# A change to a kernel

A Trainium2 kernel in raw Bass. Each change is traced through the code before it is run; then its result is given, and at the end why.

## The inputs

From the reference program:

~~~python
D_MODEL = 1024
BATCH = 1
SEQ = 256
DEPTH = 2
DEC_BATCH = 1
DEC_SEQ = 32
PAST_LEN = 512
CHUNK = 64
HEAD_DIM = 64
A_HEADS = 4
IDX_HEADS = 8
IDX_DIM = 32
TOPK_MAX = 256
B_GROUPS = 4
B_CHUNK = 128
C_HEADS = 4
D_HEADS = 4
BRANCH_WIDTH = 4 * HEAD_DIM
N_BRANCH = 4
D_FF = 2816
CONV_W = 3
Q_BLOCK = 128
ROPE_THETA = 10000.0
EPS = 1e-6
F_BIAS_INIT = 2.0
IN_SIZES = (A_HEADS * HEAD_DIM, A_HEADS * HEAD_DIM, A_HEADS * HEAD_DIM,
            IDX_HEADS * IDX_DIM, IDX_DIM, IDX_HEADS,
            B_GROUPS * HEAD_DIM, B_GROUPS * HEAD_DIM,
            C_HEADS * HEAD_DIM, C_HEADS * HEAD_DIM, C_HEADS * HEAD_DIM, C_HEADS,
            D_HEADS * HEAD_DIM, D_HEADS * HEAD_DIM, D_HEADS * HEAD_DIM)
IN_COLS = sum(IN_SIZES)
kernel_name = 'hybrid_streaming_encoder_step'
~~~

The reference program's inputs, by name, type and shape:

~~~text
x_prompt: float32 [1, 256, 1024]
x_sample: float32 [1, 32, 1024]
cache_a_k: float32 [2, 1, 512, 4, 64]
cache_a_v: float32 [2, 1, 512, 4, 64]
cache_a_kidx: float32 [2, 1, 512, 32]
cache_c_k: float32 [2, 1, 512, 4, 64]
cache_c_v: float32 [2, 1, 512, 4, 64]
cache_c_logf: float32 [2, 1, 512, 4]
cache_d_k: float32 [2, 1, 512, 4, 64]
cache_d_v: float32 [2, 1, 512, 4, 64]
state_ffn_conv: float32 [2, 1, 2, 5632]
c_prompt: float32 [1, 1024]
c_sample: float32 [1, 1024]
norm1_g: float32 [2, 1024]
norm2_g: float32 [2, 1024]
w_mod: float32 [2, 1024, 6144]
b_mod: float32 [2, 6144]
w_in: float32 [2, 1024, 3116]
f_bias: float32 [2, 4]
lnv_g: float32 [2, 256]
lnv_b: float32 [2, 256]
w_spatial: float32 [2, 4, 128, 128]
b_spatial: float32 [2, 4, 128]
w_branch: float32 [2, 4, 256, 1024]
w_gate: float32 [2, 1024, 4096]
b_gate: float32 [2, 4096]
w_out: float32 [2, 1024, 1024]
w_up: float32 [2, 1024, 5632]
w_conv: float32 [2, 3, 5632]
b_conv: float32 [2, 5632]
w_down: float32 [2, 2816, 1024]
final_g: float32 [1024]
~~~

## The kernel

This version passes the check below. Parts that the changes do not touch are left out, as marked.

~~~python
from contextlib import ExitStack
import concourse.bass as bass
from concourse import mybir
F32 = mybir.dt.float32
F32R = mybir.dt.float32r
ALU = mybir.AluOpType
ACT = mybir.ActivationFunctionType
X = mybir.AxisListType.X
P = 128
DM = 1024
DEPTH = 2
TP, TS = 256, 32
T = TP + TS
PAST = 512
# ... lines 15 to 19 left out
KT = DM // P
FT = FF // P
# ... lines 22 to 28 left out
NIN = 26
# ... lines 30 to 34 left out
MOD_BANK = 5
FROW, WROW = 0, 32
F_AT, W_AT = 64, 96
PIECE = 1024
NMOD = 48
MOD_A = 16
# ... lines 41 to 46 stand in the diff
DOWN_SPLIT = (8, 7, 7)
BR_BANKS = (2, 3, 4, 6, 7)
IN_CHUNKS = ((0, 1), (1, 3), (3, 5), (5, 7), (7, 8), (8, 8))
UP_CHUNKS = ((0, 2), (2, 5), (5, 8))
# ... lines 51 to 82 left out
def parts_of(q):
    if q >= S_OUT:
        return [(("piece", NMOD + q + 1), 0, KT, 0)]
# ... lines 86 to 100 left out
def mod_step(n):
    return 8 + 2 * n + (n >= MOD_B_PAIRS)
NSPLIT = Q_DOWN + KT * 3
NPIECE = NMOD + NSPLIT
NSTEP = NSPLIT - 1
RING = 4
# ... lines 107 to 126 left out
V_BS = V_FB + 1
NVEC = V_BS + 2 * P
M_MOD, M_G1, M_G2, NMV = 0, NMOD, NMOD + KT, NMOD + 2 * KT
N_PROJ_STORES = 10
# ... lines 131 to 137 stand in the diff
        def place(name, shape, dt, at=None):
            size = 4
            for n in shape[1:]:
                size *= n
            size = (size + 31) // 32 * 32
            off = top[0] if at is None else at
            if at is None:
                top[0] = off + size
                assert top[0] <= 224 * 1024 - 64, (name, top[0])
            return nc.alloc_sbuf_tensor_at(name, shape, dt, offset=off), off, size
        base = (nc.sbuf_base + 31) // 32 * 32
        top[0] = base
        raw, _, _ = place("raw", [P, RING, PIECE], F32)
        whi, _, _ = place("whi", [P, RING, PIECE], F32R)
        wlo, _, _ = place("wlo", [P, RING, PIECE], F32R)
        cst, _, _ = place("cst", [P, NCONST], F32)
        vec, _, _ = place("vec", [P, NVEC], F32)
        x, _, _ = place("x", [P, KT, T], F32)
        work, work_at, _ = place("work", [P, KT, T], F32)
        hh, _, _ = place("hh", [P, KT, CC], F32R)
        hl, _, _ = place("hl", [P, KT, CC], F32R)
        oh, _, _ = place("oh", [P, KT, CC], F32R)
        ol, _, _ = place("ol", [P, KT, CC], F32R)
        proj, proj_at, proj_n = place("proj", [P, NIN, T], F32)
        gates, gates_at, gates_n = place("gates", [P, 4 * KT, T], F32)
        kvk, kv_at, _ = place("kvk", [P, 2, PAST], F32)
        kvv, _, _ = place("kvv", [P, 4, 2 * P], F32)
        mraw, _, _ = place("mraw", [P, 2, PIECE], F32)
        kix, kix_at, _ = place("kix", [P, PAST], F32)
        wsp, wsp_at, _ = place("wsp", [P, 4, P], F32)
        mod_rows, _, _ = place("mod_rows", [P, 4 * P], F32, at=wsp_at)
        first, _, n = place("first", [P, MOD_A, PIECE], F32, at=proj_at)
# ... lines 170 to 176 stand in the diff
        at = [gates_at]
        def scratch(name, shape):
            t, off, n = place(name, shape, F32, at=at[0])
            at[0] += n
            assert at[0] <= gates_at + gates_n, name
# ... lines 182 to 186 left out
        sums_m, _, n = place("merged", [P, KT, T], F32, at=merged_at)
        assert n <= at[0] - merged_at
# ... lines 189 to 191 left out
        fl8 = scratch("fl8", [P, 2, T])
        fcum = scratch("fcum", [P, TP + PAST + TS])[0:8]
        fr8 = scratch("fr8", [P, TP + PAST + TS])
        gb_at = at[0]
# ... lines 196 to 201 stand in the diff
        cpad, _, _ = place("cpad", [P, 32 * (KT + 1)], F32)
        sel, _, _ = place("sel", [P, 32], F32)
        quarters, _, _ = place("quarters", [P, 4], F32)
        w_rows, _, _ = place("w_rows", [P, 2, TS], F32)
        positive, _, n = place("positive", [P, 2, PAST + TS], F32, at=work_at)
        assert n <= KT * T * 4
        mod, _, _ = place("mod", [P, NMOD, 2], F32)
        mvec, _, _ = place("mvec", [P, DEPTH * NMV], F32)
        norm_a, _, _ = place("norm_a", [P, 2, KT, 2], F32)
        d_new, _, _ = place("d_new", [TS, 2, P], F32, at=kix_at)
        tail, _, _ = place("tail", [P, 2 * FT, 2, 2], F32)
# ... lines 213 to 218 stand in the diff
        def sem(name):
            return ctx.enter_context(nc.semaphore(name))
        per_layer = {}
        def signal(name, n):
            per_layer[name] = n
            return sem(name)
        raw_loaded = [sem(f"raw_loaded{s}") for s in range(RING)]
        bank_free = [sem(f"bank_free{b}") for b in range(2)]
        TILES2 = (DOWN_TILE + KT) // 2
        start_loaded = sem("start_loaded")
        consts_loaded = sem("consts_loaded")
        y_stored = sem("y_stored")
# ... lines 231 to 237 left out
        first_loaded = [sem(f"first_loaded{i}") for i in range(MOD_A_PAIRS)]
        scale_known = sem("scale_known")
        first_gap = sem("first_gap")
        c_loaded, x_loaded = sem("c_loaded"), sem("x_loaded")
        mod_loaded = signal("mod_loaded", 2 * 16 * MOD_PAIRS)
        mod_read = signal("mod_read", MOD_PAIRS)
        hi_ready = signal("hi_ready", NSTEP)
        lo_ready = signal("lo_ready", NSTEP)
        piece_done = signal("piece_done", NSTEP + 24)
        rows_taken = signal("rows_taken", 2)
        rows_turned = signal("rows_turned", 2)
# ... lines 249 to 256 left out
        hl_ready = signal("hl_ready", 2 * KT)
# ... lines 258 to 324 left out
        convolved = signal("convolved", 2 * FT)
        silued = signal("silued", FT)
        product_ready = signal("product_ready", FT)
        fah_ready = signal("fah_ready", FT)
# ... lines 329 to 334 stand in the diff
        start_at["squares_added"] = KT
        start_at.update(mod_read=MOD_A_PAIRS, rows_taken=2, rows_turned=2, mod_ready=2, uh_ready=KT, ul_ready=KT)
        settled = sem("settled")
        def upto(l, signal, k=None):
            n = per_layer[signal.name]
            return l * n + ((n if k is None else k) + start_at.get(signal.name, 0))
        def taken(l, tiles):
            return l * TILES2 + (tiles + 1)
        def slot_for(l, piece):
            return (l * NSTEP + piece) % RING
        def loaded(l, piece, more=0):
# ... lines 346 to 352 stand in the diff
                return q + 1
            if q >= S_OUT:
                return q + 1 + 24
            return last_tile(q) + 1
        def split_at(n):
            return [q for q in range(AHEAD, S_OUT + AHEAD) if max(done(q - RING), 0) == n]
# ... lines 359 to 367 left out
        def _(sp):
            rounds = stream.rearrange("l (r s) p n -> l r s p n", s=2)
            sp.dma_start(cmod[:, :, 0:2], c_fm).then_inc(c_loaded, 16)
            def load_first(a, b):
                for i in range(a, b):
                    sp.dma_start(first[:, i, :], mod_first[i]).then_inc(first_loaded[i // 2], 16)
            sp.dma_start(x[:], x_fm).then_inc(x_loaded, 16)
            sp.dma_start(cst[:, 0:EARLY_CONST], consts[:, 0:EARLY_CONST]).then_inc(start_loaded, 16)
            sp.dma_start(mvec[:], mod_vecs[:, 0:DEPTH * NMV]).then_inc(start_loaded, 16)
            load_first(MOD_A // 2, MOD_A)
            load_first(0, MOD_A // 2)
            for l in range(DEPTH):
                def load_piece(q):
                    slot = slot_for(l, q)
                    if l or q >= RING:
                        sp.wait_ge(lo_ready, upto(l, lo_ready, q - RING + 1))
                    for tile, a, e, c in parts_of(q):
                        o = raw[:, slot, c * P:(c + e - a) * P]
                        if tile[0] == "half":
                            halves = lambda ap: ap.rearrange("p (k h n) -> p k h n", k=KT, h=2)
                            sp.dma_start(halves(raw[:, slot, :])[:, :, c, :],
                                         halves(stream[l, tile[1]])[:, :, 0, :]).then_inc(raw_loaded[slot], 16)
                        elif tile[0] == "branch":
                            w = stream[l, NMOD + NIN + 4 * KT + 2 * BRANCHES[tile[1]] + tile[2] // 4]
                            n = tile[2] % 4 * P
                            sp.dma_start(o.rearrange("p (k n) -> p k n", n=P),
                                         w.rearrange("p (k n) -> p k n", k=2)[:, a:e, n:n + P]).then_inc(raw_loaded[slot], 16)
                        else:
                            w = stream[l, tile[1] if tile[0] == "piece" else NMOD + NIN + KT * BRANCHES[tile[1]] + tile[2]]
                            sp.dma_start(o, w[:, a * P:e * P]).then_inc(raw_loaded[slot], 16)
                for q in range(RING + RING * l):
                    load_piece(q)
                if l == 0:
                    sp.dma_start(cst[:, EARLY_CONST:], consts[:, EARLY_CONST:]).then_inc(consts_loaded, 16)
                    sp.dma_start(fg[:], final_g).then_inc(consts_loaded, 16)
                sp.wait_ge(bank_free[0], taken(l, 0))
                sp.wait_ge(bank_free[1], taken(l, 0))
                sp.wait_ge(mod_ready, upto(l, mod_ready, 0))
# ... lines 406 to 413 stand in the diff
                                slot = slot_for(l, q + j)
# ... lines 415 to 420 stand in the diff
                first_store = piece_at(33) + 6
                for q in range(RING, S_OUT):
                    if l == 0 or q >= 2 * RING:
                        load_piece(q)
                    if q == 5:
                        load_mod(0)
                    if q == 6:
                        sp.dma_start(kix[:], kidx_t[l]).then_inc(kix_loaded, 16)
                    if q == 7:
                        sp.dma_start(kvk[:], keys_t[l, 2]).then_inc(kv_d_loaded, 16)
                        sp.dma_start(kvv[:], vals[l, 2]).then_inc(kv_d_loaded, 16)
                    if q in after:
                        load_mod(after[q])
                    if q == piece_at(32) + 5:
                        sp.wait_ge(d_out, upto(l, d_out))
                        sp.dma_start(kvk[:], keys_t[l, 1]).then_inc(kv_c_loaded, 16)
                        sp.dma_start(kvv[:], vals[l, 1]).then_inc(kv_c_loaded, 16)
                    if q == piece_at(41) + 5:
                        sp.wait_ge(pv_done, upto(l, pv_done, 4))
                        sp.dma_start(kvk[:], keys_t[l, 0]).then_inc(kv_a_loaded, 16)
                        sp.dma_start(kvv[:], vals[l, 0]).then_inc(kv_a_loaded, 16)
# ... lines 442 to 447 left out
                        sp.dma_start(o_ki[l], proj[0:IDX, AKI, :]).then_inc(proj_stored, 16)
                        sp.dma_start(o_vb[l, 0], proj[:, BV, TP:T]).then_inc(proj_stored, 16)
                        sp.dma_start(o_vb[l, 1], proj[:, BV + 1, TP:T]).then_inc(proj_stored, 16)
                        sp.dma_start(o_logf[l], lf[0:NH, :]).then_inc(proj_stored, 16)
# ... lines 452 to 458 stand in the diff
                sp.wait_ge(y_ready, k // 2 + 1)
                sp.dma_start(y_fm[:, k:k + 2, :], work[:, k:k + 2, :]).then_inc(y_stored, 16)
            sp.wait_ge(y_stored, 16 * KT // 2)
            sp.wait_ge(proj_stored, DEPTH * 16 * N_PROJ_STORES)
            sp.wait_ge(tail_stored, DEPTH * 16 + 1)
        @block.gpsimd
        def _(pool):
            for s in (*bank_free, lo_ready, piece_done, tail_stored):
                pool.sem_inc(s, 1)
            for l in range(DEPTH):
                def low(slot, q):
                    pool.wait_ge(hi_ready, upto(l, hi_ready, q + 1))
                    nc.gpsimd.tensor_tensor(wlo[:, slot, :], raw[:, slot, :], whi[:, slot, :].bitcast(F32),
                                                  ALU.subtract).then_inc(lo_ready, 1)
                def lows(a, b):
                    n = (b - a) // RING
                    if n:
                        with pool.Fori(0, n) as r:
                            for j in range(RING):
                                low(slot_for(l, a + j), r * RING + (a + j))
                    for q in range(a + n * RING, b):
                        low(slot_for(l, q), q)
                def norm_low(n, a=0, b=KT):
                    high, dst, src, w = (hh, hl, work, T) if n == 1 else (oh, ol, hup, CC)
                    for k in range(a, b):
                        pool.wait_ge(hh_ready, upto(l, hh_ready, (n - 1) * KT + k + 1))
                        nc.gpsimd.tensor_tensor(dst[:, k, 0:w], src[:, k, :], high[:, k, 0:w].bitcast(F32),
                                                ALU.subtract).then_inc(hl_ready, 1)
# ... lines 487 to 493 left out
                if l == 0:
                    pool.wait_ge(first_gap, 1)
                    nc.gpsimd.tensor_tensor(ol[:, :, TP:TP + 2], mod[:, 0:KT, :], oh[:, :, TP:TP + 2].bitcast(F32),
# ... lines 497 to 501 left out
                lows(q, NSTEP + (AHEAD if l + 1 < DEPTH else 0))
        @block.tensor
        def _(pe):
# ... lines 505 to 509 left out
            def mod_quad(bank, j, half, pieces):
# ... lines 511 to 515 left out
                i.then_inc(mod_read, 1)
            def mod_turn(bank, blocks, taken_rows):
                pe.wait_ge(rows_taken, taken_rows)
                for m in range(4):
                    i = mm(ps[:, bank, m * 32:m * 32 + 2 * blocks], mod_rows[:, m * P:(m + 1) * P],
                           sel[:, 0:2 * blocks], start=True, stop=True, skip_group_check=True)
                i.then_inc(rows_turned, 1)
# ... lines 523 to 541 left out
            for l in range(DEPTH):
# ... lines 543 to 549 left out
                def product(out, slot, wcols, terms, ready=None, before=0):
                    n = len(terms)
                    for i, (k, high, low) in enumerate(terms):
# ... lines 553 to 557 left out
                        last = mm(out, wlo[:, slot, a:b], high, start=False, stop=(i == n - 1 and wcols[3]))
                    return last
                def highs_then_lows(out, slot, terms, q, first=True, final=True, ready=None):
# ... lines 561 to 565 left out
                    pe.wait_ge(lo_ready, upto(l, lo_ready, q + 1))
                    for i, (k, high, low) in enumerate(terms):
                        last = mm(out, wlo[:, slot, i * P:(i + 1) * P], high, start=False, stop=(i == len(terms) - 1 and final))
# ... lines 569 to 578 left out
                def highs_first(out, q, terms):
# ... lines 580 to 583 left out
                    pe.wait_ge(lo_ready, upto(l, lo_ready, q + 1))
                    for i, (k, high, low) in enumerate(terms):
                        last = mm(out, wlo[:, slot, k * P:(k + 1) * P], high, start=False, stop=(i == KT - 1))
                    return last
                def mixer_tile(n, out, terms, ready=None):
                    for i, (high, low) in enumerate(terms):
                        q, c = divmod(CHUNK0[n] + i, KT)
                        if i == 0 or c == 0:
                            pe.wait_ge(lo_ready, upto(l, lo_ready, q + 1))
# ... lines 593 to 597 left out
                        last = mm(out, wlo[:, slot, w], high, start=False, stop=(i == len(terms) - 1))
                    last.then_inc(piece_done, 1)
# ... lines 600 to 836 left out
                for q, tile in enumerate(TILES):
# ... lines 838 to 842 left out
                    if q < NI:
                        if l or q >= AHEAD:
                            pe.wait_ge(lo_ready, upto(l, lo_ready, q + 1))
# ... lines 846 to 859 left out
                    else:
                        pe.wait_ge(bank_free[TURN0[q] % 2], taken(l, TURN0[q] // 2))
                        mixer_tile(q, ps[:, TURN0[q] % 2, 0:T], [(hh[:, k, 0:T], hl[:, k, 0:T]) for k in range(KT)],
                                   hl_ready if q == NI else None)
# ... lines 864 to 933 left out
                        attend(0, t - 32, CQ, CK, CV)
                    if 42 <= t < 52:
                        attend(1, t - 42, AQ, AK, AV)
                    for n in range(mod_pairs(l)):
# ... lines 938 to 944 stand in the diff
                    t = OUT_TILE + m
                    pe.wait_ge(lo_ready, upto(l, lo_ready, S_OUT + m + 1))
                    pe.wait_ge(bank_free[t % 2], taken(l, t // 2))
                    product(ps[:, t % 2, 0:T], slot_for(l, S_OUT + m), (1, 0, True, True), merged_terms,
                            merged_l if m == 0 else None).then_inc(piece_done, 1)
                def up_piece(slot, q, bank, convolved_tiles):
                    pe.wait_ge(hi_ready, upto(l, hi_ready, q + 1))
                    pe.wait_ge(convolved, upto(l, convolved, convolved_tiles))
                    highs_then_lows(ps[:, bank, 2:2 + CC], slot, up_terms, q).then_inc(piece_done, 1)
                for j in range(NU):
                    pe.wait_ge(lo_ready, upto(l, lo_ready, S_UP + j + 1))
                    o = ps[:, up_bank(j), 2:2 + CC]
                    if j == 0:
                        pe.wait_ge(pads_ready, upto(l, pads_ready, 1))
                        i = first_tile(o, slot_for(l, S_UP), 2)
                    else:
                        i = product(o, slot_for(l, S_UP + j), (1, 0, True, True), u_terms[2])
                    i.then_inc(piece_done, 1)
                pe.wait_ge(pads_ready, upto(l, pads_ready, 2))
                def passes(j, chunks, weights=whi, rows=oh, ready=None, last=False):
                    slot = slot_for(l, S_UP + 4 + j)
                    for k in range(*chunks):
                        if ready is not None:
                            pe.wait_ge(ready, upto(l, ready, KT + k + 1))
                        i = mm(ps[:, UPB + j, 2:2 + CC], weights[:, slot, k * P:(k + 1) * P], rows[:, k, :],
                               start=(weights is whi and rows is oh and k == 0), stop=(last and k == chunks[1] - 1))
                    if last:
# ... lines 972 to 974 left out
                for j in range(2):
                    for k in range(early):
                        passes(j, (k, k + 1), ready=hh_ready)
                        passes(j, (k, k + 1), rows=ol, ready=hl_ready)
# ... lines 979 to 981 left out
                pe.wait_ge(lo_ready, upto(l, lo_ready, S_UP + 5))
                passes(0, (0, KT), weights=wlo)
                passes(0, (early, KT), rows=ol, ready=hl_ready, last=True)
                passes(1, (early, KT), rows=ol)
                pe.wait_ge(lo_ready, upto(l, lo_ready, S_UP + 6))
                passes(1, (0, KT), weights=wlo, last=True)
                for j in range(2, 4):
                    pe.wait_ge(hi_ready, upto(l, hi_ready, S_UP + 4 + j + 1))
                    pe.wait_ge(convolved, upto(l, convolved, j + 1))
# ... lines 991 to 993 left out
                    pe.wait_ge(lo_ready, upto(l, lo_ready, S_UP + 4 + j + 1))
                    passes(j, (0, KT), weights=wlo, last=True)
                with pe.Fori(0, 2 * FT // 4 - 2) as r:
                    for j in range(4):
                        up_piece(slot_for(l, S_UP + j), r * 4 + (S_UP + 8 + j), UPB + j, r * 4 + (j + 5))
                pe.wait_ge(convolved, upto(l, convolved, 2 * FT - 2))
                pe.sem_inc(settled, 1)
                for m in range(KT):
# ... lines 1002 to 1004 left out
                    for c in range(3):
                        n = 3 * m + c
                        pe.wait_ge(hi_ready, upto(l, hi_ready, S_DOWN + n + 1))
# ... lines 1008 to 1010 left out
                        highs_then_lows(ps[:, t % 2, 0:CC], slot_for(l, S_DOWN + n), terms, S_DOWN + n, c == 0, c == 2).then_inc(piece_done, 1)
                        k0 += DOWN_SPLIT[c]
            pe.wait_ge(squares_added, upto(DEPTH, squares_added, -1))
            mm(ps[:, 7, 0:T], cst[:, C_ONE:C_ONE + P], work[:, 0, :], start=True, stop=False)
            pe.wait_ge(squared, upto(DEPTH, squared, 0))
            mm(ps[:, 7, 0:T], cst[:, C_ONE:C_ONE + P], work[:, KT - 1, :], start=False, stop=True).then_inc(sums_ready, 1)
        @block.scalar
        def _(act):
# ... lines 1019 to 1030 left out
            A(rstd[:], ps[:, 7, 0:T], ACT.Ln, scale=1.0 / DM, bias=eps).then_inc(act_own, 1)
# ... lines 1032 to 1039 left out
            for l in range(DEPTH):
# ... lines 1041 to 1044 left out
                def high(q):
                    slot = slot_for(l, q)
                    act.wait_ge(raw_loaded[slot], loaded(l, q))
# ... lines 1048 to 1051 left out
                    A(whi[:, slot, :], raw[:, slot, :], ACT.Copy).then_inc(hi_ready, 1)
                def high_in_loop(r, q, k, step):
                    slot = slot_for(l, q)
                    act.wait_ge(raw_loaded[slot], loaded(l, q, r * (16 * step // RING)))
                    act.wait_ge(piece_done, upto(l, piece_done, r * step + k))
                    A(whi[:, slot, :], raw[:, slot, :], ACT.Copy).then_inc(hi_ready, 1)
# ... lines 1058 to 1088 left out
                if l == 0:
                    high(0)
                    act.wait_ge(mod_ready, upto(0, mod_ready, 0))
                    A(oh[:, :, TP:TP + 2], mod[:, 0:KT, :], ACT.Copy).then_inc(first_gap, 1)
# ... lines 1093 to 1132 left out
                def relu(n):
# ... lines 1134 to 1137 left out
                    else:
                        A(positive[:, n - 2 * IH, :], flat[:, 1024:1024 + PAST + TS], ACT.Relu).then_inc(relued, 1)
# ... lines 1140 to 1283 left out
                high(S_OUT + AHEAD)
                act.wait_ge(merged_l, upto(l, merged_l))
                u_shift(2)
                for m in range(KT):
                    square(m, OUT_TILE + m)
                    u_high(2, m)
                    high(S_OUT + m + 1 + AHEAD)
# ... lines 1291 to 1305 left out
                def up_tile(p, odd, g, r):
# ... lines 1307 to 1315 left out
                    A(conv[:, u, :], ps[:, bank, 2:2 + CC], ACT.Identity, scale=vec[:, at(V_CONV + 2 * 2 * FT + g * FT)],
# ... lines 1317 to 1322 left out
                def silu(p, odd):
                    act.wait_ge(convolved, upto(l, convolved, p * 2 + 1))
                    if not isinstance(p, int) or p >= 2:
                        act.wait_ge(product_ready, upto(l, product_ready, p - 1))
                    A(ps[:, SILB + odd, 0:CC], conv[:, 2 * odd, :], ACT.Silu).then_inc(silued, 1)
                def product_high(p, odd):
                    act.wait_ge(product_ready, upto(l, product_ready, p + 1))
                    A(fah[:, bass.ds(p, 1), :] if not isinstance(p, int) else fah[:, p:p + 1, :],
                            ps[:, PRODB + odd:PRODB + odd + 1, 0:CC], ACT.Copy).then_inc(fah_ready, 1)
# ... lines 1332 to 1344 left out
                silu(0, 0)
                product_high(0, 0)
                with act.Fori(0, FT // 2 - 1) as r:
                    for odd in range(2):
# ... lines 1349 to 1354 stand in the diff
                    u_shift(1)
                def square_down(m):
                    square(m, DOWN_TILE + m)
                    if l + 1 < DEPTH:
# ... lines 1359 to 1361 left out
                for m in range(KT):
                    split_pieces(S_DOWN + 3 * m + (m == 0), S_DOWN + 3 * m + 2)
                    if m:
                        square_down(m - 1)
                    split_pieces(S_DOWN + 3 * m + 2, S_DOWN + 3 * m + 3)
                square_down(KT - 1)
            act.wait_ge(sums_ready, upto(DEPTH, sums_ready, 1))
            A(rstd[:], ps[:, 7, 0:T], ACT.Ln, scale=1.0 / DM, bias=eps).then_inc(fin[2], 1)
# ... lines 1370 to 1372 left out
        def _(dve):
# ... lines 1374 to 1377 left out
            V.tensor_scalar(cs, cs, 1.0, None, ALU.add).then_inc(c_ready, 1)
# ... lines 1379 to 1382 left out
            def newton(link, n):
                y, v = rstd[:], ps[:, 7, 0:T]
                link(V.scalar_tensor_tensor(v, v, n * EPS, y, ALU.add, ALU.mult))
                link(V.scalar_tensor_tensor(v, v, -0.5 / n, y, ALU.mult, ALU.mult))
                link(V.scalar_tensor_tensor(y, v, 1.5, y, ALU.add, ALU.mult))
            def add_square(l, n, k):
# ... lines 1389 to 1394 left out
                last = KT - 1 if l < DEPTH else KT - 2
                V.tensor_tensor(work[:, 0, :] if k == last else ps[:, 7, 0:T], ps[:, 7, 0:T], work[:, k, :],
                                ALU.add).then_inc(squares_added, 1)
            def mod_take(bank, pairs_read):
                dve.wait_ge(mod_read, pairs_read)
                V.tensor_copy(mod_rows[:], ps[:, bank, :]).then_inc(rows_taken, 1)
            def mod_add(bank, turned_rows, m0, blocks, at):
                dve.wait_ge(rows_turned, turned_rows)
                for m in range(4):
                    tiles = slice(m0 + m, m0 + 4 * blocks, 4)
                    i = V.tensor_tensor(mod[:, tiles, :],
                                        ps[:, bank, m * 32:m * 32 + 2 * blocks].rearrange("p (j g) -> p j g", g=2),
                                        mvec[:, at + m:at + 4 * blocks:4].unsqueeze(2).broadcast_to([P, blocks, 2]), ALU.add)
                i.then_inc(mod_ready, 1)
            def norm_scale(link, n, scale_at, g_at):
                link(V.tensor_scalar(norm_a[:, n], mod[:, scale_at:scale_at + KT, :], 1.0, None, ALU.add))
                link(V.tensor_tensor(norm_a[:, n], norm_a[:, n], mvec[:, g_at].unsqueeze(2).broadcast_to([P, KT, 2]), ALU.mult))
            dve.wait_ge(start_loaded, 16 * 2)
            quarter = lambda g: cst[:, C_ID + 32 * g:C_ID + 32 * g + 32]
            V.tensor_tensor(sel[:], quarter(0), quarter(1), ALU.add).then_inc(c_ready, 1)
            for g in (2, 3):
                dve.wait_ge(c_ready, g + 2)
                V.tensor_tensor(sel[:], sel[:], quarter(g), ALU.add).then_inc(c_ready, 1)
            V.tensor_reduce(quarters[:], cst[:, C_ID:C_ID + P].rearrange("p (g n) -> p g n", g=4), X, ALU.add).then_inc(c_ready, 1)
# ... lines 1419 to 1427 left out
            newton(first_link, DM)
# ... lines 1429 to 1442 left out
            for l in range(DEPTH):
# ... lines 1444 to 1471 left out
                def scale_tile(t, bank, at, scale):
# ... lines 1473 to 1484 left out
                    i.then_inc(in_scaled if t < S_OUT else up_scaled, 1)
# ... lines 1486 to 1508 left out
                def rotate(n):
# ... lines 1510 to 1512 left out
                    if t == AKI:
# ... lines 1514 to 1516 left out
                        V.tensor_tensor(proj[k, AKI, :], ps[k, b, 0:T], scr[k, n % 2, :], ALU.add).then_inc(roped, 1)
# ... lines 1518 to 1520 left out
                    V.tensor_tensor(proj[:, t, :], ps[:, b, 0:T], scr[:, n % 2, :], ALU.add).then_inc(roped, 1)
# ... lines 1522 to 1539 left out
                def add_score(n):
# ... lines 1541 to 1548 left out
                    else:
                        dve.wait_ge(scored, upto(l, scored, n))
                        V.scalar_tensor_tensor(s, d, w, s, ALU.mult, ALU.add).then_inc(scored, 1)
# ... lines 1552 to 1567 left out
                def mask_z(h):
                    z = ps[:, 2 + h % 2, :].rearrange("p (a n) -> p a n", n=P)[:, 0:3:2, :]
                    dve.wait_ge(z_ready, upto(l, z_ready, h + 1))
                    V.tensor_tensor(z, z, strict.unsqueeze(1).broadcast_to([P, 2, P]), ALU.add).then_inc(z_masked, 1)
                def keep(h):
                    b = h % 2
                    dve.wait_ge(z_log, upto(l, z_log, h + 1))
                    V.scalar_tensor_tensor(d_keep[:, b, :], ps[:, 2 + b, :], 0.0, d_keep[:, b, :], ALU.max, ALU.add).then_inc(keep_ready, 1)
# ... lines 1576 to 1648 left out
                def add_up(b, m):
# ... lines 1650 to 1656 left out
                    if b == NB - 1:
                        V.tensor_tensor(y, y, sums_m[:, m, :], ALU.add).then_inc(merged, 1)
                    elif late(TILES[n]) >= 0:
                        V.tensor_tensor(sums_m[:, m, :], y, sums_m[:, m, :], ALU.add).then_inc(late_added, 1)
                    else:
                        V.tensor_tensor(sums_m[:, m, :], y, sums_m[:, m, :], ALU.add).then_inc(bank_free[TURN0[n] % 2], 1)
# ... lines 1663 to 1674 left out
                for tile in TILES:
# ... lines 1676 to 1692 left out
                    if t == 7:
                        rotate(2)
                        V.tensor_tensor(wsp[:], wsp[:], cst[:, C_SPAT:C_SPAT + P].unsqueeze(1).broadcast_to([P, 4, P]), ALU.mult).then_inc(spatial_masked, 1)
# ... lines 1696 to 1712 left out
                    if t == 17:
                        dve.wait_ge(dots_summed, upto(l, dots_summed))
                        V.tensor_copy(score[0:TS, 3 * P:], flat[0:TS, 1024:1024 + PAST + TS]).then_inc(scored, 1)
# ... lines 1716 to 1732 left out
                    if t == 15:
                        dve.wait_ge(f_moved, upto(l, f_moved))
                        in_order(V.tensor_scalar(lf[:], fl8[0:8, 1, :], vec[0:8, V_FB:V_FB + 1], 0.0, ALU.add, ALU.min))
                        dve.wait_ge(f_log, upto(l, f_log))
                        ones8 = lambda n: cst[0:8, C_ONE:C_ONE + 1].broadcast_to([8, n])
                        in_order(V.tensor_tensor(lf[:], lf[:], fl8[0:8, 0, :], ALU.subtract))
                        in_order(V.tensor_tensor_scan(fcum[:, 0:TP], ones8(TP), lf[:, 0:TP], 0.0, ALU.mult, ALU.add))
                        in_order(V.tensor_tensor_scan(fcum[:, TP:TP + PAST], ones8(PAST), lfp[:], 0.0, ALU.mult, ALU.add))
                        in_order(V.tensor_tensor_scan(fcum[:, TP + PAST:], ones8(TS), lf[:, TP:T],
                                                      fcum[:, TP + PAST - 1:TP + PAST], ALU.mult, ALU.add))
                    if t == 16:
                        for b in range(2):
                            r = 64 * b
                            V.tensor_scalar(fr8[r:r + 8], fcum[:], cst[0:8, C_FR:C_FR + 1], cst[0:8, C_FR + 1:C_FR + 2], ALU.mult, ALU.add)
                            for j in range(2):
                                h = 2 * j + b
                                x0, x1 = (cst[0:8, C_FL + 2 * h + i:C_FL + 2 * h + i + 1] for i in range(2))
                                V.tensor_scalar(fl8[r:r + 8, j, 0:TP], fcum[:, 0:TP], x0, x1, ALU.mult, ALU.add)
                                i = V.tensor_scalar(fl8[r:r + 8, j, TP:T], fcum[:, TP + PAST:], x0, x1, ALU.mult, ALU.add)
# ... lines 1752 to 1754 left out
                    if t == 19:
                        dve.wait_ge(spatial_ready, upto(l, spatial_ready))
                        for j in range(2):
                            bs = vec[:, V_BS + j * P:V_BS + (j + 1) * P]
                            z = ps[:, 6 + j, 0:TP].rearrange("p (c n) -> p c n", c=2)
                            V.tensor_tensor(z, z, bs.unsqueeze(1).broadcast_to([P, 2, P]), ALU.add)
                            in_order(V.tensor_tensor(ps[:, 6 + j, TP:T], ps[:, 6 + j, TP:T], bs[:, 0:TS], ALU.add))
# ... lines 1762 to 1768 left out
                    if t == 22:
                        dve.wait_ge(znew_ready, upto(l, znew_ready))
                        z4 = znew.rearrange("p b (j n) -> p b j n", j=2)
                        V.tensor_tensor(z4, z4, strict[0:TS, 0:TS].unsqueeze(1).unsqueeze(1).broadcast_to([TS, 2, 2, TS]), ALU.add).then_inc(znew_masked, 1)
                        mask_z(1)
                        keep(0)
                    if t == 23:
                        dve.wait_ge(znew_log, upto(l, znew_log))
                        V.scalar_tensor_tensor(keep_new, znew, 0.0, keep_new, ALU.max, ALU.add).then_inc(znew_keep, 1)
# ... lines 1778 to 1799 left out
                    if 32 < t <= 42:
                        attend(0, t - 32)
                    if 42 < t <= 52:
                        attend(1, t - 42)
                    if t == 54:
# ... lines 1805 to 1813 stand in the diff
                        if t == mod_step(MOD_PAIRS - 1) + 1:
                            mod_take(MOD_BANK, upto(l, mod_read, MOD_PAIRS))
                        if t == mod_step(MOD_PAIRS - 1) + 2:
                            mod_add(MOD_BANK, upto(l, rows_turned, 2), 0, MOD_A_PAIRS // 2, (l + 1) * NMV)
                dve.wait_ge(merged_l, upto(l, merged_l))
                V.memset(hup[:, :, TP:TP + 2], 0.0)
                V.memset(ps[:, 2:6, 0:2], 0.0).then_inc(pads_ready, 1)
                for m in range(KT):
                    dve.wait_ge(piece_done, upto(l, piece_done, done(S_OUT + m)))
# ... lines 1823 to 1828 left out
                newton(in_order, DM)
# ... lines 1830 to 1837 left out
                def convolve(p, odd, g):
# ... lines 1839 to 1849 left out
                    conv_link(V.scalar_tensor_tensor(conv[:, u, :], up[:, 1:1 + CC], w[1], conv[:, u, :], ALU.mult, ALU.add))
                    V.scalar_tensor_tensor(conv[:, u, :], up[:, 0:CC], w[0], conv[:, u, :], ALU.mult, ALU.add).then_inc(convolved, 1)
                def multiply(p, odd):
                    dve.wait_ge(silued, upto(l, silued, p + 1))
                    dve.wait_ge(convolved, upto(l, convolved, p * 2 + 2))
                    V.tensor_tensor(ps[:, PRODB + odd, 0:CC], ps[:, SILB + odd, 0:CC], conv[:, 2 * odd + 1, :], ALU.mult).then_inc(product_ready, 1)
                def product_low(p, odd):
                    dve.wait_ge(fah_ready, upto(l, fah_ready, p + 1))
                    o = (bass.ds(p, 1) if not isinstance(p, int) else slice(p, p + 1))
                    V.tensor_tensor(fal[:, o, :], ps[:, PRODB + odd:PRODB + odd + 1, 0:CC], fah[:, o, :].bitcast(F32), ALU.subtract).then_inc(fal_ready, 1)
# ... lines 1860 to 1873 left out
                with dve.Fori(0, FT // 2 - 1) as r:
# ... lines 1875 to 1878 left out
                    assert count[0] - before == CONV_LINKS, count[0] - before
                count[0] += CONV_LINKS * (FT // 2 - 2)
                conv_at[0] = 0
                multiply(FT - 1, 1)
                product_low(FT - 1, 1)
# ... lines 1884 to 1894 stand in the diff
            count = [0]
            def link(ins):
                count[0] += 1
                ins.then_inc(fin[4], 1)
                dve.wait_ge(fin[4], count[0])
            newton(link, DM)
            for k in range(0, KT, 2):
                V.tensor_tensor(work[:, k:k + 2, :], x[:, k:k + 2, :], rstd[:].unsqueeze(1).broadcast_to([P, 2, T]),
                                ALU.mult).then_inc(y_ready, 1)
CONV_LINKS = 4
_OUTS = [("y_fm", (P, KT, T)), ("o_proj", (DEPTH, 6, P, 2, T)), ("o_ki", (DEPTH, IDX, T)), ("o_vb", (DEPTH, 2, P, TS)),
         ("o_logf", (DEPTH, NH, T)), ("o_conv", (DEPTH, P, 2 * FT, 4))]
def _constants(np):
    c = np.zeros((P, NCONST), np.float32)
    i, j = np.arange(P)[:, None], np.arange(P)[None, :]
    c[:, C_ID:C_ID + P] = i == j
    for at, width in ((C_PA, HD), (C_PI, IDX)):
# ... lines 1912 to 1914 left out
    c[:, C_ADM:C_ADM + P] = np.where((i < 64) & (j >= 64), INADMISSIBLE, 0)
    c[:, C_CAUSAL:C_CAUSAL + P] = np.where(j <= i, 0, MASKED)
    c[:, C_STRICT:C_STRICT + P] = np.where(i < j, 0, MASKED)
    c[:, C_STRICT1:C_STRICT1 + P] = i < j
    c[:, C_SPAT:C_SPAT + P] = i <= j
    c[:, C_NTRI:C_NTRI + P] = -(i >= j).astype(np.float32)
    c[:, C_NONE:C_NONE + P] = -1
    c[:, C_ONE:C_ONE + P] = 1
    c[0:TS, C_REP:C_REP + P] = (np.arange(TS)[:, None] == j % TS)
    pos = np.concatenate([np.arange(TP), PAST + np.arange(TS)]).astype(np.float32)
    for width, cos_at, sin_at in ((HD, C_COSA, C_SINA), (IDX, C_COSI, C_SINI)):
        half = width // 2
        inv = np.float32(10000.0) ** (-np.arange(half, dtype=np.float32) / np.float32(half))
        ang = inv[np.arange(P) % half][:, None] * pos[None, :]
        c[:, cos_at:cos_at + T] = np.cos(ang)
        c[:, sin_at:sin_at + T] = np.sin(ang) * np.where(np.arange(P) % width < half, -1, 1)[:, None]
    c[:, C_NEW:C_NEW + TS] = np.where(np.arange(TS)[None, :] <= np.arange(P)[:, None] % TS, 0, MASKED)
# ... lines 1932 to 1941 left out
def _layout(np, a):
    def fm(v):
        v = v.reshape(*v.shape[:-1], v.shape[-1] // P, P)
        return np.moveaxis(v, -1, 0)
    out = {}
    tokens = np.concatenate([a["x_prompt"][0], a["x_sample"][0]])
    out["x_fm"] = fm(tokens).transpose(0, 2, 1)
# ... lines 1949 to 1957 stand in the diff
        return w.reshape(KT, P, n, P).transpose(2, 1, 0, 3).reshape(n, P, DM)
    widths = [256, 256, 256, 256, 32, 8, 256, 256, 256, 256, 256, 4, 256, 256, 256]
    at = np.concatenate([[0], np.cumsum(widths)])
    vecs = np.zeros((DEPTH, P, NVEC), np.float32)
    for l in range(DEPTH):
        (q, k, v, qi, ki, w, bu, bv, cq, ck, cv, cf, dq, dk, dv) = (
            a["w_in"][l][:, at[i]:at[i + 1]] for i in range(len(widths)))
        misc = np.zeros((DM, P), np.float32)
# ... lines 1966 to 1968 left out
        w_in = np.concatenate([qi, ki, ki, ki, ki, misc, bu, bv, dq, dk, dv, q, k, v, cq, ck, cv], axis=1)
        s = np.zeros((NSPLIT, P, PIECE), np.float32)
        s[Q_IN:Q_GATE] = tiles_of(w_in)
        s[Q_GATE:Q_BRANCH] = tiles_of(a["w_gate"][l])
        s[Q_BRANCH:Q_OUT] = a["w_branch"][l].reshape(4, 2, P, 2, 512).transpose(0, 3, 2, 1, 4).reshape(8, P, PIECE)
        s[Q_OUT:Q_UP] = tiles_of(a["w_out"][l])
        s[Q_UP:Q_DOWN].reshape(FT, 2, P, PIECE)[:, 0] = tiles_of(a["w_up"][l][:, :FF])
        s[Q_UP:Q_DOWN].reshape(FT, 2, P, PIECE)[:, 1] = tiles_of(a["w_up"][l][:, FF:])
        down = a["w_down"][l].reshape(FT, P, KT, P).transpose(2, 1, 0, 3)
        k0 = 0
        for c, n in enumerate(DOWN_SPLIT):
            s[Q_DOWN + c::3][:, :, :n * P] = down[:, :, k0:k0 + n].reshape(KT, P, n * P)
            k0 += n
        stream[l] = np.concatenate([s[:NIN], mod[l, MOD_A:], mod[(l + 1) % DEPTH, :MOD_A], s[NIN:]])
        v = vecs[l]
# ... lines 1984 to 1986 left out
        v[:, V_CONV:V_CB] = fm(a["w_conv"][l]).reshape(P, -1)
        v[:, V_CB:V_ST] = fm(a["b_conv"][l])
        v[:, V_ST:V_FB] = fm(a["state_ffn_conv"][l, 0]).transpose(0, 2, 1).reshape(P, -1)
        v[0:4, V_FB] = a["f_bias"][l]
        v[4:8, V_FB] = a["f_bias"][l]
        v[:, V_BS:V_BS + 2 * P] = np.repeat(a["b_spatial"][l].reshape(2, 2, P).transpose(1, 0, 2), 64, axis=0).reshape(P, 2 * P)
    out["stream"], out["vecs"], out["consts"] = stream, vecs, _constants(np)
    out["final_g"] = fm(a["final_g"])
    keys = np.stack([a["cache_a_k"], a["cache_c_k"], a["cache_d_k"]], axis=1)[:, :, 0]
    out["keys_t"] = keys.reshape(DEPTH, 3, PAST, 2, P).transpose(0, 1, 4, 3, 2)
    vals = np.stack([a["cache_a_v"], a["cache_c_v"], a["cache_d_v"]], axis=1)[:, :, 0]
    out["vals"] = vals.reshape(DEPTH, 3, 4, P, 256).transpose(0, 1, 3, 2, 4)
    ki_t = a["cache_a_kidx"][:, 0].transpose(0, 2, 1)
    out["kidx_t"] = np.concatenate([ki_t] * 4, axis=1)
    lp = a["cache_c_logf"][:, 0].transpose(0, 2, 1)
    out["logf_past"] = np.concatenate([lp, lp], axis=1)
    out["w_sp_t"] = a["w_spatial"].transpose(0, 3, 1, 2)
    return {k: np.ascontiguousarray(v) for k, v in out.items()}
def kernel(**inputs):
    import numpy as np
    import concourse.bacc as bacc
    from concourse.bass_utils import run_bass_kernel_spmd
    a = _layout(np, {k: np.asarray(v) for k, v in inputs.items()})
# ... lines 2010 to 2012 left out
    encoder(nc, *args)
    r = run_bass_kernel_spmd(nc, [a], core_ids=[0]).results[0]
    y = r["y_fm"].transpose(2, 1, 0).reshape(T, DM)
    rows = r["o_proj"].transpose(1, 0, 4, 3, 2).reshape(6, DEPTH, T, NH, HD)
    split = lambda v: (np.ascontiguousarray(v[:, None, :TP]), np.ascontiguousarray(v[:, None, TP:]))
    ki = split(r["o_ki"].transpose(0, 2, 1))
    lf = split(r["o_logf"].transpose(0, 2, 1))
    vb = np.ascontiguousarray(r["o_vb"].transpose(0, 3, 1, 2).reshape(DEPTH, 1, TS, 2 * P))
    conv = r["o_conv"].transpose(0, 3, 2, 1).reshape(DEPTH, 1, 4, 2 * FF)
    ak, av, ck, cv, dk, dv = (split(rows[i]) for i in range(6))
    return (np.ascontiguousarray(y[None, :TP]), np.ascontiguousarray(y[None, TP:]), *ak, *av, *ki, vb, *ck, *cv, *lf, *dk, *dv,
            np.ascontiguousarray(conv[:, :, 0:2]), np.ascontiguousarray(conv[:, :, 2:4]))
~~~

## The check

Each version is built for the chip and then run in the instruction-level simulator with its race detector on. The run must end, and the outputs must be finite and agree with the reference within bounds. A version can fail by a data race, a semaphore race, a deadlock, NaN or inf, wrong values, a read of memory that it has not written, or a refusal by the build. The simulator fills memory that was never written with NaN and refuses most reads of bytes that still belong to an earlier tile.

## Change 1, to the kernel above

~~~diff
--- before.py
+++ after.py
@@ -41,6 +41,9 @@
 MOD_A_PAIRS, MOD_PAIRS = MOD_A // 2, NMOD // 2
 MOD_B_PAIRS = MOD_PAIRS - MOD_A_PAIRS
 MOD_BLOCKS = NMOD // 4
+MOD_SIDE = 16
+SIDE_STEPS = (2, 3, 2, 3, 2, 2, 2, 0)
+SIDE_LOADS = {8: (2, 4), 12: (4, 6), 14: (6, 8), 16: (8, 9), 18: (9, 11), 20: (11, 13), 22: (13, 16)}
 Q_IN, Q_GATE, Q_BRANCH, Q_OUT, Q_UP = 0, 26, 58, 66, 74
 Q_DOWN = Q_UP + 2 * FT
 S_OUT, S_UP, S_DOWN = Q_OUT - 1, Q_UP - 1, Q_DOWN - 1
@@ -131,7 +134,7 @@
 CC = T + 2
 GAP = 2 + TP
 UPB, SILB, PRODB = 0, 4, 6
-def encoder(nc, x_fm, mod_first, mod_vecs, c_fm, stream, vecs, consts, final_g, keys_t, vals, kidx_t, logf_past, w_sp_t,
+def encoder(nc, x_fm, mod_first, mod_side, mod_vecs, c_fm, c_rows, stream, vecs, consts, final_g, keys_t, vals, kidx_t, logf_past, w_sp_t,
             y_fm, o_proj, o_ki, o_vb, o_logf, o_conv):
     with ExitStack() as ctx:
         top = [0]
@@ -170,7 +173,7 @@
         assert n <= gates_at + gates_n - proj_at
         fah, _, n = place("fah", [P, FT, CC], F32R, at=proj_at)
         fal, _, n2 = place("fal", [P, FT, CC], F32R, at=proj_at + n)
-        hup, _, n3 = place("hup", [P, KT, CC], F32, at=proj_at + n + n2)
+        hup, hup_at, n3 = place("hup", [P, KT, CC], F32, at=proj_at + n + n2)
         assert n + n2 + n3 <= gates_at + gates_n - proj_at and n + n2 >= proj_n
         probs, _, n = place("probs", [P, 1024], F32, at=work_at)
         probs_t, _, n2 = place("probs_t", [P, 8, P], F32, at=work_at + n)
@@ -196,6 +199,9 @@
         gb = scratch("gb", [P, GB, T])
         lfp, _, _ = place("lfp", [8, PAST], F32, at=gb_at + 7 * T * 4)
         conv, _, _ = place("conv", [P, 4, CC], F32, at=kv_at)
+        side_w, _, n = place("side_w", [P, 2, PIECE], F32, at=hup_at)
+        assert n <= n3
+        side_products, _, _ = place("side_products", [P, PIECE], F32, at=kv_at)
         lf, _, _ = place("lf", [8, T], F32)
         small, _, _ = place("small", [P, 64], F32)
         cmod, _, _ = place("cmod", [P, KT, 4], F32)
@@ -213,6 +219,7 @@
         fg, _, _ = place("fg", [P, KT], F32)
         rstd, _, _ = place("rstd", [P, T], F32)
         shifts, _, _ = place("shifts", [P, NI, 2], F32)
+        mod_sums, _, _ = place("mod_sums", [P, MOD_SIDE, 2], F32)
         ctx.enter_context(nc.sbuf_tensor("fence", [P, top[0] - base + 64], mybir.dt.uint8))
         ps = ctx.enter_context(nc.psum_tensor("ps", [P, 8, 512], F32))
         flat = ps[:].rearrange("p b n -> p (b n)")
@@ -329,6 +336,9 @@
         fal_ready = signal("fal_ready", FT)
         c_ready, c_exp, c_sig = sem("c_ready"), sem("c_exp"), sem("c_sig")
         y_ready = sem("y_ready")
+        c_rows_loaded, c_rows_silued = sem("c_rows_loaded"), sem("c_rows_silued")
+        side_loaded = [sem(f"side_loaded{s}") for s in range(4)]
+        side_read = sem("side_read")
         fin = [sem(f"final{i}") for i in range(6)]
         start_at = {"lo_ready": 1, "piece_done": 1, "tail_stored": 1}
         start_at["squared"] = KT
@@ -346,7 +356,11 @@
             at = l * NSTEP + piece
             return more + 16 * sum(len(parts_of(n % NSTEP)) for n in range(at % RING, at + 1, RING))
         def mod_pairs(l):
-            return MOD_PAIRS if l + 1 < DEPTH else MOD_B_PAIRS
+            return MOD_PAIRS if l + 1 < DEPTH else own_pairs(l)
+        def own_pairs(l):
+            return MOD_B_PAIRS - (MOD_SIDE // 2 if l else 0)
+        def side_buffer(i):
+            return side_w[:, i % 2, :] if i % 4 < 2 else mraw[:, i % 2, :]
         act_own, dve_own = sem("act_own"), sem("dve_own")
         def done(q):
             if q < 0:
@@ -406,8 +420,26 @@
                 sp.dma_start(vec[:], vecs[l]).then_inc(vecs_loaded, 16)
                 sp.dma_start(wsp[:], w_sp_t[l]).then_inc(vecs_loaded, 16)
                 sp.dma_start(lfp[:], logf_past[l]).then_inc(vecs_loaded, 16)
-                def out_rounds():
-                    with sp.Fori(0, (NSTEP - S_OUT) // 4) as r:
+                def load_side(a, b):
+                    for i in range(a, b):
+                        if i >= 4:
+                            sp.wait_ge(side_read, i - 3)
+                        sp.dma_start(side_buffer(i), mod_side[i]).then_inc(side_loaded[i % 4], 16)
+                def down_pairs():
+                    for q in range(S_DOWN, NSTEP, 2):
+                        sp.wait_ge(lo_ready, upto(l, lo_ready, q - 2))
+                        for j in range(2):
+                            slot = slot_for(l, q + j)
+                            sp.dma_start(raw[:, slot, :], rounds[l, (NMOD + q + 1) // 2, j]).then_inc(raw_loaded[slot], 16)
+                        if q == S_DOWN:
+                            sp.wait_ge(hl_ready, upto(l, hl_ready))
+                            load_side(0, 2)
+                        if q - S_DOWN == 8:
+                            sp.wait_ge(c_rows_silued, 1)
+                        if q - S_DOWN in SIDE_LOADS:
+                            load_side(*SIDE_LOADS[q - S_DOWN])
+                def out_rounds(last):
+                    with sp.Fori(0, (last - S_OUT) // 4) as r:
                         for q in (S_OUT, S_OUT + 2):
                             sp.wait_ge(lo_ready, upto(l, lo_ready, r * 4 + (q - 2)))
                             for j in range(2):
@@ -415,6 +447,8 @@
                                 sp.dma_start(raw[:, slot, :], rounds[l, r * 2 + (NMOD + q + 1) // 2, j]).then_inc(raw_loaded[slot], 16)
                 def load_mod(n):
                     sp.wait_ge(mod_read, upto(l, mod_read, n))
+                    if l and n == 0:
+                        sp.wait_ge(side_read, MOD_SIDE)
                     sp.dma_start(mraw[:], rounds[l, NIN // 2 + n].rearrange("s p n -> p s n")).then_inc(mod_loaded, 32)
                 after = {piece_at(mod_step(n)) + 6: n + 1 for n in range(mod_pairs(l) - 1)}
                 stores = dict(enumerate((AK, AV, CK, CV, DK, DV)))
@@ -452,7 +486,13 @@
                     if 0 <= q - first_store < 6:
                         t = stores[q - first_store]
                         sp.dma_start(o_proj[l, q - first_store], proj[:, t:t + 2, :]).then_inc(proj_stored, 16)
-                out_rounds()
+                if l:
+                    out_rounds(NSTEP)
+                else:
+                    sp.wait_ge(mod_read, upto(l, mod_read))
+                    sp.dma_start(mraw[:], c_rows.unsqueeze(0).broadcast_to([P, 2, PIECE])).then_inc(c_rows_loaded, 16)
+                    out_rounds(S_DOWN)
+                    down_pairs()
                 sp.wait_ge(tap_ready, upto(l, tap_ready))
                 sp.dma_start(o_conv[l], tail[:].rearrange("p t s c -> p t (s c)")).then_inc(tail_stored, 16)
             for k in range(0, KT, 2):
@@ -938,7 +978,7 @@
                         if mod_step(n) == t:
                             mod_pair(n)
                     if t == mod_step(MOD_B_PAIRS - 1) + 1:
-                        mod_turn(MOD_BANK, MOD_B_PAIRS // 2, upto(l, rows_taken, 1))
+                        mod_turn(MOD_BANK, own_pairs(l) // 2, upto(l, rows_taken, 1))
                     if t == mod_step(MOD_PAIRS - 1) + 1 and l + 1 < DEPTH:
                         mod_turn(MOD_BANK, MOD_A_PAIRS // 2, upto(l, rows_taken, 2))
                 for m in range(KT):
@@ -1349,6 +1389,10 @@
                         up_pair(r * 2 + (2 + odd), odd, r)
                 silu(FT - 1, 1)
                 product_high(FT - 1, 1)
+                if l + 1 < DEPTH:
+                    act.wait_ge(c_rows_loaded, 16)
+                    act.wait_ge(convolved, upto(l, convolved))
+                    A(flat[:, 1024:3072], mraw[:].rearrange("p s n -> p (s n)"), ACT.Silu).then_inc(c_rows_silued, 1)
                 exp_and_log()
                 act.wait_ge(fal_ready, upto(l, fal_ready))
                 if l + 1 < DEPTH:
@@ -1805,9 +1849,12 @@
                         dve.wait_ge(mod_ready, upto(l, mod_ready, 1))
                         norm_scale(in_order, 1, 4 * KT, slice(l * NMV + M_G2, l * NMV + M_G2 + KT))
                     if t == mod_step(MOD_B_PAIRS - 1) + 1:
-                        mod_take(MOD_BANK, upto(l, mod_read, MOD_B_PAIRS))
+                        mod_take(MOD_BANK, upto(l, mod_read, own_pairs(l)))
                     if t == mod_step(MOD_B_PAIRS - 1) + 2:
-                        mod_add(MOD_BANK, upto(l, rows_turned, 1), MOD_A, MOD_B_PAIRS // 2, l * NMV + MOD_A)
+                        if l:
+                            V.tensor_tensor(mod[:, NMOD - MOD_SIDE:, :], mod_sums[:],
+                                            mvec[:, l * NMV + NMOD - MOD_SIDE:l * NMV + NMOD].unsqueeze(2).broadcast_to([P, MOD_SIDE, 2]), ALU.add)
+                        mod_add(MOD_BANK, upto(l, rows_turned, 1), MOD_A, own_pairs(l) // 2, l * NMV + MOD_A)
                     if t in last_rounds:
                         choose(2, last_rounds[t], t == 47)
                     if l + 1 < DEPTH:
@@ -1884,11 +1931,23 @@
                 if l + 1 < DEPTH:
                     dve.wait_ge(mod_ready, upto(l, mod_ready, 2))
                     norm_scale(in_order, 0, KT, slice((l + 1) * NMV + M_G1, (l + 1) * NMV + M_G1 + KT))
+                def mod_side_sums(a, b):
+                    for i in range(a, b):
+                        if i == 0:
+                            dve.wait_ge(c_rows_silued, 1)
+                        dve.wait_ge(side_loaded[i % 4], 16 * (i // 4 + 1))
+                        if i:
+                            dve.wait_ge(side_read, i)
+                        for g in range(2):
+                            k = V.scalar_tensor_tensor(side_buffer(i) if g else side_products[:], side_buffer(i), 1.0, flat[:, 1024 * (g + 1):1024 * (g + 2)],
+                                                       ALU.mult, ALU.mult, accum_out=mod_sums[:, i, g:g + 1])
+                        k.then_inc(side_read, 1)
                 for m in range(KT):
                     dve.wait_ge(piece_done, upto(l, piece_done, done(S_DOWN + 3 * m + 2)))
                     add_back(m, DOWN_TILE + m, 40, (0, TP + 2))
                     if l + 1 < DEPTH:
                         u_low(1, m, DOWN_TILE + m)
+                        mod_side_sums(sum(SIDE_STEPS[:m]), sum(SIDE_STEPS[:m + 1]))
                     elif m < KT - 1:
                         add_square(l + 1, 1, m)
             dve.wait_ge(fin[3], 1)
@@ -1949,9 +2008,11 @@
     mod = np.stack([w.reshape(4, 2, P, MOD_BLOCKS, 512).transpose(3, 0, 2, 1, 4).reshape(NMOD, P, PIECE)
                     for w in a["w_mod"]])
     out["mod_first"] = mod[0, :MOD_A]
+    out["mod_side"] = a["w_mod"][1].T[(NMOD - MOD_SIDE) * P:].reshape(MOD_SIDE, P, DM)
     out["mod_vecs"] = np.stack([np.concatenate([fm(a["b_mod"][l]), fm(a["norm1_g"][l]), fm(a["norm2_g"][l])], axis=1)
                                 for l in (*range(DEPTH), 0)], axis=1).reshape(P, -1)
     out["c_fm"] = fm(np.concatenate([a["c_prompt"], a["c_sample"]])).transpose(0, 2, 1)
+    out["c_rows"] = np.concatenate([a["c_prompt"], a["c_sample"]])
     stream = np.zeros((DEPTH, NPIECE, P, PIECE), np.float32)
     def tiles_of(w):
         n = w.shape[1] // P
~~~

### Trace

1. The hunks in order.
 - Constants: `MOD_SIDE`, `SIDE_STEPS`, `SIDE_LOADS`.
 - Signature: inputs `mod_side` and `c_rows`.
 - SBUF: `side_w` over `hup`, `side_products` at `kv_at`, and new `mod_sums` (128 bytes).
 - Semaphores: `c_rows_loaded`, `c_rows_silued`, four `side_loaded`, `side_read`.
 - Helpers: `own_pairs` (16, then 8 in layer 1) and `side_buffer`.
 - Sync queue: `load_side`, `down_pairs`, `out_rounds(last)`, a wait in `load_mod`, and the `c_rows` load into `mraw`.
 - Tensor: block count of `mod_turn`.
 - Scalar: Silu of `mraw` into `flat[:, 1024:3072]`, banks 2 to 5.
 - Vector: counts in `mod_take`/`mod_add`, an add from `mod_sums`, and `mod_side_sums` in the down loop.
 - Host: `mod_side`, `c_rows`.

2. Does the split of the piece loads keep every index? S_OUT = 65, S_DOWN = 117, NSTEP = 141. `out_rounds(S_DOWN)` makes (117-65)/4 = 13 trips, and `down_pairs` takes q = 117, 119, ..., 139. At q = 117 the round is (48+118)//2 = 83, so pieces 166 and 167, which equal NMOD+q+1 onward. The last, q = 139, reads round 94, pieces 188 and 189. The wait `upto(l, lo_ready, q - 2)` frees slots of q-4 and q-3, as in the loop form. The indices agree.

3. Do the new arguments bind in order? The dictionary now runs x_fm, mod_first, mod_side, mod_vecs, c_fm, c_rows, stream, and the signature has the same order. The lines that make `args` are left out.

4. Does `mod_side` hold the right columns? `.T[(48-16)*128:]` gives columns 4096 to 6143 as 16 tiles, with partition p of tile i holding column 4096+128i+p. The add writes `mod[:, 32:]` with `mvec` at l*NMV+32. The pieces used in layer 1 are 8 pairs, 16 pieces, blocks 4 to 7, tiles 16 to 31. `mod_add` with 4 blocks covers `slice(16+m, 32, 4)`. Together they cover tiles 16 to 47 once. Prompt is row 0 and sample row 1 in both `c_fm` and `c_rows`, matching g. Values line up.

5. Who owns `mraw` when `c_rows` lands? The queue waits `mod_read` at 24+8 = 32, the last of layer 0's 24 pairs after the 8 initial ones. That pair is at tile step 8+46+1 = 55, inside the mixer loop, which needs only pieces below S_OUT, all issued already. No cycle there. Silu waits `c_rows_loaded` 16. Side loads 2 and 3 into `mraw` come at offset 8 behind `c_rows_silued`. Closed.

6. Can Silu overwrite live PSUM? Banks 0 to 3 hold up tiles and 4, 5 Silu outputs. `act.wait_ge(convolved, upto(l, convolved))` waits for every convolution, and `product_high(FT - 1, 1)` just before waits `product_ready` at FT, so every `multiply` has read banks 4 and 5. Down matmuls use `t % 2`, banks 0 and 1; statistics use bank 7. The Trainium skill's page on PSUM makes any two engines on one bank and quadrant at once an error, so no other engine may use banks 2 to 5 unordered while Vector's side sums read them; the printed down code keeps to that. Lines of `square`, `u_low` and the tap copy are left out.

7. Is `hup` dead when side loads 0 and 1 arrive? 8192 bytes fit in 8*290*4 = 9280. The load waits `hl_ready` at 2*KT, and the last of these increments comes from `norm_low(2)`, which reads `hup` and follows the high halves. Closed.

8. Is `side_products` over `conv` safe? Scalar's accesses to `conv` all precede its Silu of `mraw`, and that Silu is issued only after the waits on `product_ready` at FT and on all of `convolved`, which cover Vector's own earlier instructions on `conv`; the first side sum waits `c_rows_silued`. The next foreign write is `kvk` at q == 7 of layer 1, after `load_mod(0)` at q == 5, which waits `side_read` 16. 4096 bytes equal `kvk`'s size.

9. Trip counts of the side sums: cumulative 2, 5, 7, 10, 12, 14, 16, 16.
 - Trip i = 0: waits Silu and `side_loaded[0]` 16. g = 0 writes `side_products`, g = 1 overwrites the buffer it reads, then `side_read` becomes 1.
 - i = 4: waits `side_loaded[0]` 32; the load waited `side_read` 1.
 - i = 15: `side_loaded[3]` 64, and the load waited 12.
 Each semaphore slot has one load in flight. Rewrites of `side_products` are ordered by `dve.wait_ge(side_read, i)`. Vector is strict FIFO by the Trainium skill's tensor engine page, so the increment on g = 1 covers g = 0.

10. Could Sync and Vector block each other? Offset 12 needs `side_read` 2: m = 0, pieces to offset 2, issued. Offset 14 needs 4: m = 1, sides 2 to 4, all issued by 12. Its pieces need lo of offset 11, which follows `square_down(1)`, hence `add_back(1)`, behind sides 0 and 1. Offset 18 needs lo of 15, behind `square_down(2)` and sides up to 4, issued at 12; then `side_read` 7, sides up to 6, issued at 14. Offset 20 needs lo of 17, behind `square_down(3)` and sides up to 6, issued at 14; then `side_read` 9 at m = 3, sides 7 and 8, issued at 14 and 16. Offset 22 needs 12, m = 4, sides 10 and 11, issued at 18 and 20. No cycle.

11. Is the read of `mod_sums` in layer 1 ordered after the last accumulation? No direct wait for 16 stands on Vector. Yet `load_mod(0)` waits `side_read` 16, its load feeds the pairs, and `mod_take` waits `mod_read` before the add. The chain closes it. `mod_ready` on the later `mod_add` covers the new write for `norm_scale` at t == 54.

12. Can layer 1 loads reach `side_w` early? `lfp` lies in the same gates area. Sync first waits `bank_free` at TILES2+1 for both banks, which needs the last down tiles freed. If that release sits in `add_back(7)` (left out), it follows all 16 sums, as `SIDE_STEPS[7]` is 0.

13. Are the operands legal? One PSUM input and one SBUF input, fp32, with an accumulator; the skill's limit is one PSUM tensor input. Silu writes 2048 fp32 to PSUM, below 4K. That the accumulator adds for this instruction is not stated by the Trainium skill; the finite host layout assumes it. The broadcast DMA repeats only its source, which is permitted.

14. Forecast: no fault is found in the printed lines. The riskiest access is the reuse of `mraw` and `kvk` in layer 1, closed by `sp.wait_ge(side_read, MOD_SIDE)`; residual doubt lies in unseen users of banks 2 to 5. A pass is expected.

Verdict before the run: it passes the check (chance of passing: 80 in 100).

### Result

The version passed the check.

## Why change 1 passed

A near version failed with a data race:

~~~text
RaceCondition: Single-core race (core 0)
WRITE(side_products_88) without proper synchronization with prior op WRITE(side_products_88) which is DVE instruction #629, but this WRITE is only synchronized with DVE instructions through #625.
[cut]
~~~

From that version to this one:

~~~diff
--- before.py
+++ after.py
@@ -1937,6 +1937,8 @@
                             dve.wait_ge(c_rows_silued, 1)
                         dve.wait_ge(side_loaded[i % 4], 16 * (i // 4 + 1))
+                        if i:
+                            dve.wait_ge(side_read, i)
                         for g in range(2):
-                            k = V.scalar_tensor_tensor(side_products[:], side_buffer(i), 1.0, flat[:, 1024 * (g + 1):1024 * (g + 2)],
+                            k = V.scalar_tensor_tensor(side_buffer(i) if g else side_products[:], side_buffer(i), 1.0, flat[:, 1024 * (g + 1):1024 * (g + 2)],
                                                        ALU.mult, ALU.mult, accum_out=mod_sums[:, i, g:g + 1])
                         k.then_inc(side_read, 1)
~~~

The place where it could most easily have broken is `side_products`, one scratch tile that every side sum may write. In the passing version only the g = 0 instruction of each tile writes it, because the output is `side_buffer(i) if g else side_products[:]`. The next tile's g = 0 write comes after `dve.wait_ge(side_read, i)`, and `k.then_inc(side_read, 1)` sits on the g = 1 instruction of the tile before.

The near version wrote `side_products[:]` for both g and had no such wait. Two Vector writes to the same bytes then followed each other with no wait between them that covers the first. The message says this: a WRITE of `side_products_88` against a prior WRITE by DVE instruction #629, while synchronized only through #625. Which two trips these are the message does not say; likely the two writes of one tile or of neighbouring tiles.

The rule comes from the message: program order on Vector does not count as synchronization for overlapping writes. By that rule both edits are needed, though no run with only one of them is shown: the wait orders tile against tile, and the changed output removes the overlap within one tile. The g = 1 product lands in the buffer that the same instruction reads, and the reload of that buffer waits `side_read` at i-3.

On a chip. No chip run of this version is shown, and a pass in the simulator leaves that open.

The trace in hindsight. Step 9 decided it: it named the rewrites of `side_products` and quoted `dve.wait_ge(side_read, i)`, one of the two edits that the near version lacked. It gives the g = 1 output but does not say that it keeps two writes of one tile apart.

Step 9's "Each semaphore slot has one load in flight" is true; the code's `sp.wait_ge(side_read, i - 3)` bears it out. Step 10's "sides 2 to 4, all issued by 12" is true as well: side 4 is issued at 12, after 2 and 3 at 8.

Steps 3, 6 and 12 rested on left-out lines; the pass settles them for the checker, and the accumulation doubt of step 13.

To carry over. When Vector instructions in a loop share a scratch output, check that each rewrite follows a semaphore wait or an explicit drain covering the previous write, both within one trip and from trip to trip.
